# A change to a kernel

A Trainium2 kernel in raw Bass. Each change is traced through the code before it is run; then its result is given, and at the end why.

## The inputs

From the reference program:

~~~python
D_MODEL = 1024
BATCH = 1
SEQ = 2048
DEPTH = 1
GRID_W = 64
CTX_LEN = 256
MLA_HEADS = 8
MLA_Q_RANK = 256
MLA_KV_RANK = 128
MLA_NOPE = 64
MLA_ROPE = 32
MLA_V = 64
RET_HEADS = 8
RET_DK = 64
RET_DV = 64
RET_CHUNK = 128
N_EXPERTS = 16
EC_CAPACITY = 2
D_EXPERT = 768
Q_BLOCK = 128
ROPE_BASE = 10000.0
EPS = 1e-6
MIX_WIDTH = MLA_HEADS * MLA_V + RET_HEADS * RET_DV
IN_SIZES = (MLA_Q_RANK, MLA_KV_RANK, MLA_ROPE, RET_HEADS * RET_DK, RET_HEADS * RET_DK, RET_HEADS * RET_DV, RET_HEADS * RET_DV)
IN_SPLITS = tuple(int(s) for s in np.cumsum(IN_SIZES)[:-1])
D_IN = int(sum(IN_SIZES))
kernel_name = 'hybrid_mla_retention_ec_dit'
_drawn_inputs = setup_inputs
def setup_inputs(seed: int = 0) -> dict:
    key = jax.random.key(seed)
    ks = jax.random.split(key, 24)
    f32 = jnp.float32
    def nrm(k, shape, scale):
        return jax.random.normal(k, shape, f32) * scale
    def gain(k, shape):
        return 1.0 + 0.05 * jax.random.normal(k, shape, f32)
    L = DEPTH
    head_exp = 5.0 + jnp.arange(RET_HEADS, dtype=f32)
    return {
        'x': nrm(ks[0], (BATCH, SEQ, D_MODEL), 1.0),
        'c': nrm(ks[1], (BATCH, D_MODEL), 1.0),
        'ctx': nrm(ks[2], (BATCH, CTX_LEN, D_MODEL), 1.0),
        'c_ctx': nrm(ks[3], (D_MODEL,), 1.0),
        'w_ada': nrm(ks[4], (L, D_MODEL, 6 * D_MODEL), 0.5 * D_MODEL ** -0.5),
        'b_ada': nrm(ks[5], (L, 6 * D_MODEL), 0.02),
        'g_norm_mix': gain(ks[6], (L, D_MODEL)),
        'g_norm_ffn': gain(ks[7], (L, D_MODEL)),
        'w_in': nrm(ks[8], (L, D_MODEL, D_IN), D_MODEL ** -0.5),
        'g_q_lora': gain(ks[9], (L, MLA_Q_RANK)),
        'g_kv_lora': gain(ks[10], (L, MLA_KV_RANK)),
        'w_uq': nrm(ks[11], (L, MLA_Q_RANK, MLA_HEADS * (MLA_NOPE + MLA_ROPE)), MLA_Q_RANK ** -0.5),
        'w_ukv': nrm(ks[12], (L, MLA_KV_RANK, MLA_HEADS * (MLA_NOPE + MLA_V)), MLA_KV_RANK ** -0.5),
        'ret_exp_fwd': head_exp + 0.1 * jax.random.normal(ks[13], (L, RET_HEADS), f32),
        'ret_exp_bwd': head_exp + 0.1 * jax.random.normal(ks[14], (L, RET_HEADS), f32),
        'g_ret': gain(ks[15], (L, RET_HEADS * RET_DV)),
        'w_o': nrm(ks[16], (L, MIX_WIDTH, D_MODEL), MIX_WIDTH ** -0.5),
        'w_router': nrm(ks[17], (L, D_MODEL, N_EXPERTS), D_MODEL ** -0.5),
        'w_exp_gate': nrm(ks[18], (L, N_EXPERTS, D_MODEL, D_EXPERT), D_MODEL ** -0.5),
        'w_exp_up': nrm(ks[19], (L, N_EXPERTS, D_MODEL, D_EXPERT), D_MODEL ** -0.5),
        'w_exp_down': nrm(ks[20], (L, N_EXPERTS, D_EXPERT, D_MODEL), D_EXPERT ** -0.5),
        'g_final': gain(ks[21], (D_MODEL,)),
    }
def setup_inputs(seed=0):
    import zlib
    import numpy as np
    out = dict(_drawn_inputs(seed))
    spreads = {}
    factors = {'b_ada': 2.959,
     'g_norm_mix': 3.78,
     'g_norm_ffn': 4.962,
     'g_q_lora': 8.0,
     'g_kv_lora': 8.0,
     'w_uq': 3.123,
     'g_ret': 7.226}
    for name, (base, spread) in spreads.items():
        noise = np.random.default_rng([zlib.crc32(name.encode()), seed]).standard_normal(out[name].shape)
        drawn = base * np.exp(spread * noise) if base else spread * noise
        out[name] = __import__('jax').numpy.asarray(drawn.astype(out[name].dtype))
    for name, factor in factors.items():
        out[name] = (out[name] * factor).astype(out[name].dtype)
    return out
~~~

## The kernel

This version passes the check below. Parts that the changes do not touch are left out, as marked.

~~~python
import concourse.bass as bass
from concourse import mybir
from contextlib import ExitStack, contextmanager
F32 = mybir.dt.float32
U32 = mybir.dt.uint32
ALU = mybir.AluOpType
ACT = mybir.ActivationFunctionType
AX = mybir.AxisListType
P = 128
D = 1024
KD = D // P
SEQ, CTX = 2048, 256
TC, TM = CTX // P, SEQ // P
T = TC + TM
TOK = T * P
H = 8
NOPE, ROPE, DV = 64, 32, 64
DQ = NOPE + ROPE
QR, KVR = 256, 128
LAT = QR + KVR + ROPE
RW = 512
IN_PARTS = (slice(0, LAT), slice(LAT, LAT + RW), slice(LAT + RW, LAT + 2 * RW))
GRID_W = 64
ROPE_BASE = 10000.0
EPS = 1e-6
E, CAP, FE = 16, 2 * SEQ // 16, 768
# ... lines 27 to 31 left out
class Signal:
    def __init__(self, sem, per=1, lead=2, unit=1, start=None):
        self.sem, self.per, self.lead, self.unit = sem, per, lead, unit
        self.start = lead * per * unit if start is None else start
    def again(self, turns, per, unit=1):
        return Signal(self.sem, per, lead=0, unit=unit, start=self.value(turns - 1))
# ... lines 38 to 40 left out
    def wait(self, eng, turn, k=None):
        eng.wait_ge(self.sem, self.value(turn, k))
# ... lines 43 to 45 left out
class ParitySignal:
    def __init__(self, nc, ctx, name, n=1):
        self.n = n
        self.sems = [ctx.enter_context(nc.semaphore(f"{name}_{x}")) for x in ("even", "odd")]
    def wait(self, eng, turn, u):
        eng.wait_ge(self.sems[u], turn * (16 * self.n) + (2 - u) * 16 * self.n)
def signals(nc, ctx, stage, steps, dma=(), unprimed=()):
# ... lines 53 to 72 left out
class Settled:
    def __init__(self, nc, ctx):
        self.sem = ctx.enter_context(nc.semaphore("waits_settled"))
    def __call__(self, eng):
        eng.sem_inc(self.sem, 1)
def split_tensor(nc, ctx, name, shape):
    F32R = mybir.dt.float32r
    parts = ctx.enter_context(nc.sbuf_tensor(name, shape, F32R))
    size = 4
    for n in shape[1:]:
        size *= n
    whole = nc.alloc_sbuf_tensor_at(f"{name}_whole", shape, F32, offset=nc.sbuf_base - size)
    return parts, whole
# ... lines 86 to 101 left out
def load_project_weights(sp, ins, w, part, loaded):
    if part < 3:
        c = IN_PARTS[part]
        at = 0 if part == 0 else RW
        dst, src = w["in_whole"][:, 1, :, c], ins["w_in"][0].rearrange("(k p) n -> p k n", p=P)[:, :, c.start + at:c.stop + at]
    elif part == 3:
        dst, src = w["uq"][:, :, :], ins["w_uq"][0].rearrange("(k p) n -> p k n", p=P)
    else:
        ukv = ins["w_ukv"][0].rearrange("p (h c d) -> p h c d", h=H, c=2)
        dst, src = (w["k"], w["v"])[part - 4][:, :, :], ukv[:, :, part - 4, :]
    sp.dma_start(dst, src).then_inc(loaded[part + 1 if part < 3 else 0], 16)
def project(nc, ins, perm, scratch, weights, w_loaded, xt, rope, x_loaded, tables, sg, settled):
    with stage_semaphores(nc) as sem, ExitStack() as ctx:
        def sb(name, shape, dt=F32):
            return ctx.enter_context(nc.sbuf_tensor(name, shape, dt))
        w_in, w_uq, w_k, w_v = (weights[n] for n in ("in", "uq", "k", "v"))
# ... lines 118 to 125 left out
        krT = sb("kr_T", [ROPE, P])
        rterm = sb("ret_terms", [P, 2, RW])
        MW = 256
        MODS = 4 * D // MW
        mod_acc = sb("mod_sums", [P, MW])
# ... lines 131 to 134 left out
        w_qg = perm["w_qg"] = nc.alloc_sbuf_tensor_at("w_query_gate_whole", [P, 2, KD, RW], F32, offset=perm["w_qg_at"])
        mod_w = nc.alloc_sbuf_tensor_at("ada_rest", [P, 2, KD, MW], F32, offset=perm["w_qg_at"] + KD * RW * 4)
        hT, hT_whole = zip(*[split_tensor(nc, ctx, f"h_T{u}", [P, 2, KD, P]) for u in range(2)])
# ... lines 138 to 143 left out
        cos_m, sin_m = rope[:, :, 128:128 + ROPE], rope[:, :, 128 + ROPE:]
        rk, rv = (sb(f"ret_{n}_rows", [P, RW]) for n in "kv")
        kz = sb("k_zeta", [P, H, 2, 64])
        st = [sb(f"chunk_state{u}", [P, RW]) for u in range(2)]
        banks = [ctx.enter_context(nc.psum_tensor(f"bank{b}", [P, 512], F32)) for b in range(8)]
# ... lines 149 to 154 stand in the diff
        NCH = 4
        CW = 2 * D // NCH
        temps = [perm["w_qg_at"]]
# ... lines 158 to 174 left out
        acc = temp("decay_series", [P, 2 * H])
# ... lines 176 to 213 left out
        def _(sp):
            def load_x(row, u):
                sp.dma_start(xt[u][:, :], ins["x_all"][bass.ds(row, P), :]).then_inc(x_loaded.sems[u], 32)
            def load_tables(row, u):
                sp.dma_start(rope[:, u, :], ins["rope_tables"][bass.ds(row, P), :]).then_inc(tables.sems[u], 32)
            def store(t, ready, src, dst, stored):
# ... lines 220 to 228 stand in the diff
                sp.dma_start(mod_bias[0:1, u, :], ins["b_ada"][0:1, c]).then_inc(mod_loaded.sems[u], 32)
            def start_loads():
# ... lines 231 to 238 left out
                for r0, k, src in ((ROW_BADA, 48, ins["b_ada"]), (ROW_GMIX, 8, ins["g_norm_mix"]),
                                   (ROW_GFFN, 8, ins["g_norm_ffn"]), (ROW_GQ, 2, ins["g_q_lora"]),
                                   (ROW_GKV, 1, ins["g_kv_lora"])):
                    sp.dma_start(rows[r0:r0 + k, :], src.rearrange("o (j p) -> (o j) p", p=P)).then_inc(s_rows, 16)
# ... lines 243 to 253 left out
                for part in range(2, 6):
                    load_project_weights(sp, ins, weights, part, w_loaded)
            start_loads()
            sp.wait_ge(h_kept, 2)
            sp.dma_start(scratch["h"][0:P], kept).then_inc(sg["h_stored"].sem, 16)
            def turn(t, u, ahead, queries):
# ... lines 260 to 265 stand in the diff
                    load_x(row + 2 * P, u)
                if ahead:
# ... lines 268 to 270 left out
                    if queries:
                        sg["q_roped"].wait(sp, t - TC - 1)
                        settled(sp)
                    load_tables(row + P, 1 - u)
                if t0 == 1:
# ... lines 276 to 287 stand in the diff
                    sp.sem_inc(h_kept, 1)
                if ahead:
                    store(t + 1, "hT", hT_whole[1 - u][:, 1, :, :], scratch["h"][bass.ds(row + P, P)], "h_stored")
                store(t, "latT", krT[:, :], scratch["kT"][4, 0:ROPE, at], "kr_stored")
# ... lines 292 to 299 stand in the diff
                    sp.wait_ge(zero_state, 1)
                sg["state"].wait(sp, t - 1)
                settled(sp)
                store(t, "u_back", st[u][:, :], scratch["state"][at, :], "state_stored")
# ... lines 304 to 306 left out
            for n in ("kr_stored", "k_stored", "v_stored", "rk_stored", "rv_stored", "h_stored", "state_stored"):
                sg[n].wait(sp, T - 1)
            sg["q_stored"].wait(sp, TM - 1)
            sg["mod_stored"].wait(sp, MODS - 1)
        def xT(pe, t, u):
            sg["x_normed"].wait(pe, t)
            if not (isinstance(t, int) and t < TC + 2):
                sg["qT_rows"].wait(pe, t - TC - 2, 1)
# ... lines 315 to 423 left out
        def _(act):
# ... lines 425 to 449 left out
            def round_h(t, u):
                sg["z_psum"].wait(act, t - 2)
                for g in range(2):
                    k = slice(4 * g, 4 * g + 4)
                    sg["hT"].wait(act, t, 2 * g + 2)
                    act.activation(hT[u][:, 0, k, :], hT_whole[u][:, 1, k, :], ACT.Copy).then_inc(sg["h_rounded"].sem, 1)
# ... lines 456 to 537 left out
        def _(dve):
# ... lines 539 to 549 left out
                    dve.tensor_tensor(o, banks[5 + g][:, :].rearrange("p (k n) -> p k n", k=4), last(sc, P), ALU.mult).then_inc(sg["hT"].sem, 1)
                    sg["hT"].wait(dve, t, 2 * g + 1)
                    dve.tensor_tensor(o, o, last(sh, P), ALU.add).then_inc(sg["hT"].sem, 1)
            def rest(t, u):
# ... lines 554 to 560 left out
                    dve.tensor_tensor(hT[u][:, 1, k, :], hT_whole[u][:, 1, k, :], hT[u][:, 0, k, :].bitcast(F32), ALU.subtract).then_inc(sg["h_rest"].sem, 1)
            def rope_ret(t, u, bank, dst, scale, sig, stored):
                src = halves(banks[bank][:, :])
# ... lines 564 to 579 left out
                                             ALU.mult, ALU.add).then_inc(sg["mod_sums"].sem, 1)
# ... lines 581 to 677 left out
            def fold_modulation():
# ... lines 679 to 684 left out
                for w, t0, t1 in ((1, 0, TC), (0, TC, T)):
                    dve.tensor_copy(perm["tile_scale"][:, t0:t1, :], mid(perm["modcols"][:, w, 8:16], t1 - t0)).then_inc(s_fold, 1)
                    dve.tensor_copy(perm["tile_shift"][:, t0:t1, :], mid(perm["modcols"][:, w, 0:8], t1 - t0)).then_inc(s_fold, 1)
# ... lines 688 to 703 left out
            rest(0, 0)
            dve.wait_ge(s_dec_a, 14)
            dve.memset(st[0][0:64, :], 0.0).then_inc(zero_state, 1)
            dve.memset(mod_bias[:, :, :], 0.0).then_inc(zero_state, 1)
            dve.wait_ge(zero_state, 2)
# ... lines 709 to 715 stand in the diff
        F32R = mybir.dt.float32r
        w_hi = sb("w_query_gate_hi", [P, 2, KD, RW], F32R)
# ... lines 718 to 723 stand in the diff
        rk = [sb(f"chunk_k{u}", [P, RW]) for u in range(2)]
        rv = [sb(f"chunk_v{u}", [P, RW]) for u in range(2)]
        back = [sb(f"chunk_back{u}", [P, RW]) for u in range(2)]
        rq = sb("chunk_q", [P, RW])
        gate = sb("chunk_gate", [P, RW])
# ... lines 729 to 742 left out
        gret = sb("g_ret_rows", [P, RW])
        banks = [ctx.enter_context(nc.psum_tensor(f"rbank{b}", [P, 512], F32)) for b in range(8)]
# ... lines 745 to 751 stand in the diff
        b = slice(64, P)
        def heads(ap):
# ... lines 754 to 760 left out
        def _(sp):
            def load_h(row, u):
                sp.dma_start(hT_whole[u][:, 1, :, :], scratch["h"][bass.ds(row, P)]).then_inc(h_loaded.sems[u], 32)
                sp.dma_start(rope[:, u, :], ins["rope_tables"][bass.ds(row, P), :]).then_inc(h_loaded.sems[u], 32)
            def load_k(row, u):
                sp.dma_start(rk[u][:, :], scratch["rk"][bass.ds(row, P), :]).then_inc(kb_loaded.sems[u], 32)
            def load_back(row, u):
                sp.dma_start(back[u][b, :], scratch["state"][bass.ds(row + 64, 64), :]).then_inc(kb_loaded.sems[u], 32)
# ... lines 769 to 781 stand in the diff
            first_carry.wait(sp, 0, 2)
            load_back(top, 1)
            def turn(r, u, first, ahead):
                row = (T - 3) * P - r * P
                if ahead == 2:
# ... lines 787 to 794 left out
                    load_k(row, u)
                    load_back(row + P, u)
# ... lines 797 to 802 stand in the diff
            pool.memset(power[:, :], -0.5).then_inc(power_set.sem, 1)
            power_set.wait(pool, 0)
# ... lines 805 to 826 left out
            power_of(TM - 1)
        @block.tensor
        def _(pe):
            def z(r, u, bank, part, first):
                for k in range(KD):
# ... lines 832 to 842 stand in the diff
                sg["gate"].wait(pe, r - 1)
                z(r, u, 1, 1, first)
# ... lines 845 to 899 left out
        def _(act):
            def evacuate_kq(r):
                sg["s_psum"].wait(act, r - 1)
                for bank, dst in ((0, kTs), (1, qTs)):
                    sg["chunk_T"].wait(act, r, bank + 1)
                    act.activation(dst[:, :, :].rearrange("p a n -> p (a n)"), banks[2 + bank][:, :], ACT.Copy).then_inc(sg["chunk_kqT"].sem, 1)
# ... lines 906 to 914 left out
            def store(r):
                sg["y_T"].wait(act, r)
                act.activation(mixT[:, :, bass.ds((TM - 1) * P - r * P, P)], banks[7][:, :].rearrange("p (a n) -> p a n", a=4), ACT.Copy).then_inc(sg["mix_stored"].sem, 1)
            def round_h(r, u):
                h_loaded.wait(act, r, u)
                sg["z_psum"].wait(act, r - 2)
                act.activation(hT[u][:, 0, :, :], hT_whole[u][:, 1, :, :], ACT.Copy).then_inc(sg["h_rounded"].sem, 1)
# ... lines 922 to 925 left out
            def turn(r, u, first, ahead):
# ... lines 927 to 931 left out
                    store(r - 1)
                if ahead == 2:
# ... lines 934 to 945 stand in the diff
            store(TM - 1)
        @block.vector
        def _(dve):
            def split(part):
                for k in range(KD):
                    w_rounded.wait(dve, 0, part * KD + k + 1)
                    dve.tensor_tensor(w_lo[:, part, k, :], w_whole[:, part, k, :], w_hi[:, part, k, :].bitcast(F32), ALU.subtract).then_inc(w_rest.sem, 1)
            def rest_h(r, u):
                sg["h_rounded"].wait(dve, r)
                dve.tensor_tensor(hT[u][:, 1, :, :], hT_whole[u][:, 1, :, :], hT[u][:, 0, :, :].bitcast(F32), ALU.subtract).then_inc(sg["h_rest"].sem, 1)
            def rope_q(r, u):
                sig = sg["ret_q"]
                h_loaded.wait(dve, r, u)
                sg["z_psum"].wait(dve, r, 1)
                src = heads(banks[0][:, :])
                x, y = (heads(rterm[:, j, :]) for j in range(2))
                dve.tensor_tensor(x, src, mid(cos_r[:, u, :], H), ALU.mult).then_inc(sig.sem, 1)
                for half in range(2):
                    o = slice(half * 32, half * 32 + 32)
                    s = slice(32 - half * 32, 64 - half * 32)
                    dve.tensor_tensor(y[:, :, o], src[:, :, s], mid(sin_r[:, u, o], H), ALU.mult).then_inc(sig.sem, 1)
# ... lines 967 to 1009 left out
            def turn(r, u, first, ahead):
# ... lines 1011 to 1016 left out
                    next_carry(r + 1, 1 - u)
                if ahead == 2:
# ... lines 1019 to 1029 stand in the diff
            context_loaded.wait(dve, 0)
            dve.tensor_tensor(carry[0][b, :], btmp[b, :], back[1][b, :], ALU.add).then_inc(first_carry.sem, 1)
            first_carry.wait(dve, 0, 2)
            dve.sem_inc(sg["carry"].sem, 1)
            carry_decayed(0, 0)
# ... lines 1035 to 1040 stand in the diff
    "y_psum": 1, "y_mean": 1, "y_centred": 1, "y_squared": 1, "y_var": 3, "y_rows": 2, "y_T": 1, "mix_stored": 1,
    "carry": 1, "b_decayed": 1,
# ... lines 1043 to 1055 stand in the diff
            self.sums = places.enter_context(nc.sbuf_tensor("first_sums", [2 * H, P], F32))
            self.end = nc.sbuf_base
        self.x_loaded, self.att_loaded = ParitySignal(nc, ctx, "x_again_loaded"), ParitySignal(nc, ctx, "att_tile_loaded")
        self.inv_loaded = ParitySignal(nc, ctx, "att_inverse_loaded", 2)
        self.sums_loaded = ctx.enter_context(nc.semaphore("att_sums_moved"))
    def place(self, n):
        return slice(n % 2 * 512, n % 2 * 512 + 512), slice(n // 2 * 4, n // 2 * 4 + 4)
    def load_w_o(self, sp, g):
        for n in (2 * g, 2 * g + 1):
            c, k = self.place(n)
            sp.dma_start(self.w_o_whole[:, 1, k, c], self.ins["w_o"][0].rearrange("(k p) n -> p k n", p=P)[:, k, c]).then_inc(self.w_loaded[n].sem, 16)
    def load_x(self, sp, row, u):
        sp.dma_start(self.xt[u][:, :], self.ins["x_all"][bass.ds(row, P), :]).then_inc(self.x_loaded.sems[u], 32)
    def load_att(self, sp, token, u):
        sp.dma_start(self.mt_whole[u][:, 1, 0:self.KH, :], self.scratch["attT"].rearrange("(k p) n -> p k n", p=P)[:, :, bass.ds(token, P)]).then_inc(self.att_loaded.sems[u], 32)
    def load_inverse(self, sp, src, token, u):
        for w in range(2):
            heads = src.rearrange("(o k w) n -> w o k n", o=1, w=2)[w, :, :, bass.ds(token, P)]
            sp.dma_start(self.inv[u][64 * w:64 * w + 64, :, :], heads.to_broadcast([64, self.KH, P])).then_inc(self.inv_loaded.sems[u], 32)
# ... lines 1075 to 1089 left out
    def round_w_o(self, act, n):
        c, k = self.place(n)
        act.wait_ge(self.w_loaded[n].sem, self.w_loaded[n].start + 16)
# ... lines 1093 to 1110 left out
    def rest_mix(self, pool, m):
        for n, whole in self.tile_parts(m):
# ... lines 1113 to 1119 stand in the diff
    BLOCKS = H * NB
    G = 3
    GROUPS = T // G
    PAIRS = T // 2
    HELD = 8
    PAIRS_LATER = [n for n in range(1, PAIRS - 1) if n != HELD // 2]
# ... lines 1126 to 1156 stand in the diff
                turn(b // (2 * NB), b % (2 * NB), b, b < BLOCKS - 1)
        THIRD = TOK // 3
        def thirds(u, n):
            c = slice(n * THIRD, (n + 1) * THIRD)
            return (kT[u], k_whole[u], c), (qT[u], q_whole[u], slice(c.start, min(c.stop, SEQ)))
# ... lines 1162 to 1178 left out
        def _(sp):
            def load_kq(head, u):
                for dst, src in ((k_whole[u][0:NOPE, 1, :], scratch["kT_heads"][bass.ds(head, 1), :, :].rearrange("o d n -> (o d) n")),
                                 (k_whole[u][NOPE:DQ, 1, :], scratch["krT"]),
                                 (q_whole[u][:, 1, :], scratch["qT"][bass.ds(head, 1), :, CTX:].rearrange("o d n -> (o d) n"))):
                    sp.dma_start(dst, src).then_inc(kq_loaded.sems[u], 32)
            def load_v(head, u):
                v = scratch["v"].rearrange("(t p) (h d) -> p t h d", p=P, h=H)[:, :, bass.ds(head, 1), :].rearrange("p t o d -> p t (o d)")
                sp.dma_start(v1[u][:, :, :], v).then_inc(v_loaded.sems[u], 32)
            def store(head, n, b):
                sg["raw"].wait(sp, b)
                settled(sp)
                for half in range(2):
                    q = n * QB + half * HB
# ... lines 1193 to 1201 stand in the diff
                if j == NB - 2 and final_pair(pair):
                    sg["s_psum"].wait(sp, b + 1)
# ... lines 1204 to 1221 left out
        def _(pool):
            def split(head, u, n):
                for i, (x, whole, c) in enumerate(thirds(u, n)):
                    sg["rounded"].wait(pool, head, 2 * n + i + 1)
                    pool.tensor_tensor(x[:, 1, c], whole[:, 1, c], x[:, 0, c].bitcast(F32), ALU.subtract).then_inc(sg["rest"].sem, 1)
            def turn(pair, j, b, more):
# ... lines 1228 to 1233 left out
                pool.tensor_tensor(a[:, :, :], p[:, 0:G, :], p[:, G:2 * G, :], ALU.add).then_inc(sg["summed"].sem, 1)
# ... lines 1235 to 1243 left out
        def _(pe):
# ... lines 1245 to 1287 left out
            def turn(pair, j, b, more):
                nxt = (j + 1) % (2 * NB)
                u, nu = j // NB % 2, nxt // NB % 2
                if more:
                    if nxt % NB == 0:
                        head_ready(pair * 2 + 1 if nxt == NB else pair * 2 + 2, nu)
                    for kt in range(T):
                        score(nu, nxt % NB, b + 1, kt)
# ... lines 1296 to 1302 stand in the diff
                        m = weighted(u, j, b, g, range(2, G))
                    else:
                        m = weighted(u, j, b, g)
# ... lines 1306 to 1314 stand in the diff
            pe.wait_ge(ones_set, 1)
            v_loaded.wait(pe, 0, 0)
            loop(pe, turn)
            ps, p = banks[5 + (BLOCKS - 1) % 2], sc[(BLOCKS - 1) % 2]
            for kt in range(T):
# ... lines 1320 to 1324 left out
        def _(act):
            def split(head, u, n):
                kq_loaded.wait(act, head, u)
                for x, whole, c in thirds(u, n):
                    act.activation(x[:, 0, c], whole[:, 1, c], ACT.Copy).then_inc(sg["rounded"].sem, 1)
            def copy_scores(j, b, first, end):
                for kt in range(first, end):
                    if kt % G == 0:
                        sg["summed"].wait(act, b - 2, max(kt // G, 1))
                    sg["s_psum"].wait(act, b, kt + 1)
                    act.activation(sc[j % 2][:, kt, :], banks[S_BANKS[kt % 4]][:, :], ACT.Copy).then_inc(sg["scores"].sem, 1)
# ... lines 1336 to 1372 left out
        def _(dve):
# ... lines 1374 to 1376 left out
                    dve.tensor_tensor(x[:, 1, c], whole[:, 1, c], x[:, 0, c].bitcast(F32), ALU.subtract).then_inc(sg["rest"].sem, 1)
# ... lines 1378 to 1403 left out
            def shift(j, b, g):
                x = sc[j % 2][:, g * G:(g + 1) * G, :]
                sg["max_psum"].wait(dve, b)
                dve.tensor_tensor(x, x, mid(banks[4], G), ALU.subtract).then_inc(sg["shifted"].sem, 1)
# ... lines 1408 to 1427 left out
ATTENTION_STEPS = {"rounded": 6, "rest": 6, "s_psum": 18, "scores": 18, "max_keys": 10, "max_T": 1, "max_rep": 1,
                   "max_psum": 1, "shifted": 6, "probs": 6, "out_psum": 1, "out_stored": 3}
ATTENTION_STEPS_AGAIN = {"summed": ("q_psum", 5), "valued": ("q_rows", 1), "raw": ("q_roped", 1)}
ATTENTION_DMAS = ("out_stored",)
def mix_out(nc, ins, perm, scratch, sg, first, settled):
# ... lines 1433 to 1440 stand in the diff
        xn = sb("x2_normed", [P, D])
        xs = sb("x2_scaled", [P, D])
        ffn_rows = sb("ffn_rows", [P, 2, D])
        g_ffn = sb("g_ffn_rows", [P, D])
        ga1 = sb("ga1_rows", [P, D])
# ... lines 1446 to 1451 left out
        banks = [ctx.enter_context(nc.psum_tensor(f"obank{b}", [P, 512], F32)) for b in range(7)]
        x_loaded, att_loaded, inv_loaded = first.x_loaded, first.att_loaded, first.inv_loaded
        r_loaded = ctx.enter_context(nc.semaphore("w_router_loaded"))
# ... lines 1455 to 1461 stand in the diff
            for u in range(2):
                turn(u, u, u, True)
            for m in range(2, TM):
                turn(m, m % 2, 2, m < TM - 2)
        @block.sync
        def _(sp):
            sp.dma_start(all_sums[:, :], scratch["att_sum"].rearrange("h (t n) -> (h t) n", n=P)).then_inc(first.sums_loaded, 16)
            sp.dma_start(ga1[:, :], scratch["mod_rows"][:, 0:D].partition_broadcast(P)).then_inc(r_loaded, 16)
            sp.dma_start(ffn_rows[:, :, :].rearrange("p j d -> p (j d)"), scratch["mod_rows"][:, D:3 * D].partition_broadcast(P)).then_inc(r_loaded, 16)
# ... lines 1471 to 1476 left out
            def turn(m, u, behind, ahead):
# ... lines 1478 to 1486 left out
                sp.dma_start(scratch["acc"][bass.ds(m * P, P), :], x2[u][:, :]).then_inc(sg["x2_stored"].sem, 16)
# ... lines 1488 to 1491 left out
                sp.dma_start(scratch["xn2"][bass.ds(m * P, P), :], xn[:, :]).then_inc(sg["xn_stored"].sem, 16)
# ... lines 1493 to 1641 left out
def experts(nc, ins, perm, scratch, out, sg, d_loaded, settled):
    Y_BANKS = (3, 4, 5, 2)
    BITS = 30
    with ExitStack() as ctx:
        def sb(name, shape, dt=F32):
            return ctx.enter_context(nc.sbuf_tensor(name, shape, dt))
        BF16 = mybir.dt.bfloat16
        F32R = mybir.dt.float32r
        M = TM
# ... lines 1651 to 1691 left out
        rest = sb("gate_rest", [P, E, M])
# ... lines 1693 to 1709 left out
        banks = [ctx.enter_context(nc.psum_tensor(f"ebank{b}", [P, 512], F32)) for b in range(8)]
# ... lines 1711 to 2214 left out
def program(nc, ins, out, stages=9, dbg=None):
    with ExitStack() as ctx:
        def sb(name, shape, dt=F32):
            return ctx.enter_context(nc.sbuf_tensor(name, shape, dt))
        def dram(name, shape):
            return nc.dram_tensor(name, shape, F32).ap()
        perm = {
            "ident": sb("ident", [P, P]),
            "eps": sb("eps", [P, 1]),
            "cols": sb("shared_cols", [P, N_SHARED_ROWS]),
            "modcols": sb("mod_cols", [P, 2, 16]),
            "csilu": sb("ada_csilu", [P, KD, 2]),
            "ones": sb("ones_column", [P, 1]),
        }
        scratch = {
            "qT": dram("scratch_qT", [H, DQ, TOK]),
            "kT": dram("scratch_kT", [5, P, TOK]),
            "mod_rows": dram("scratch_mod_rows", [1, 4 * D]),
            "attT": dram("scratch_attT", [H * DV, SEQ]),
            "att_inv": dram("scratch_att_inv", [H, SEQ]),
# ... lines 2235 to 2246 left out
        mix_at = (nc.sbuf_usable_end - KD // 2 * SEQ * 4) // 32 * 32
# ... lines 2248 to 2250 left out
        reten = signals(nc, ctx, "ret", RETENTION_STEPS)
        atten = signals(nc, ctx, "att", ATTENTION_STEPS, ATTENTION_DMAS)
        settled = Settled(nc, ctx)
        perm["w_qg_loaded"] = [ctx.enter_context(nc.semaphore(f"w_{n}_loaded")) for n in ("query", "gate")]
# ... lines 2255 to 2260 stand in the diff
            perm["zeta"] = msb("zeta", [P, 2 * H])
            perm["xi"] = msb("xi", [P, 2 * H])
            perm["dchunk"] = msb("decay_chunk", [P, H])
            perm["decay"] = msb("decay_T", [P, H, P])
            perm["tile_scale"] = msb("tile_scale", [P, T, KD])
            perm["tile_shift"] = msb("tile_shift", [P, T, KD])
            with ExitStack() as projection:
                weights = {n: projection.enter_context(nc.sbuf_tensor(f"w_{n}_sb", shape, F32)) for n, shape in
                           (("uq", [P, 2, H * DQ]), ("k", [P, H, NOPE]), ("v", [P, H, DV]))}
                weights["in"], weights["in_whole"] = split_tensor(nc, projection, "w_in_sb", [P, 2, KD, LAT + 2 * RW])
                w_loaded = [projection.enter_context(nc.semaphore(f"proj_weights_loaded{n}")) for n in range(4)]
                xt = [projection.enter_context(nc.sbuf_tensor(f"x_tile{u}", [P, D], F32)) for u in range(2)]
                rope = projection.enter_context(nc.sbuf_tensor("rope_rows", [P, 2, 2 * 64 + 2 * ROPE], F32))
                x_loaded, tables = (ParitySignal(nc, projection, n) for n in ("x_loaded", "tables_loaded"))
                project(nc, ins, perm, scratch, weights, w_loaded, xt, rope, x_loaded, tables, proj, settled)
            if stages >= 2:
# ... lines 2277 to 2290 stand in the diff
            d_loaded = [proj[old].again(T, 1) for old in PROJECT_DMAS[:6]]
            experts(nc, ins, perm, scratch, out, expt, d_loaded, settled)
        if dbg is not None:
            with nc.semaphore("dbgs") as ds_, nc.Block() as blk:
# ... lines 2295 to 2301 left out
def shape_constants():
# ... lines 2303 to 2309 left out
    def rope(dim):
# ... lines 2311 to 2313 left out
        row, col = (n // GRID_W).astype(np.float32), (n % GRID_W).astype(np.float32)
# ... lines 2315 to 2333 left out
def kernel(**inputs):
# ... lines 2335 to 2340 left out
    ins = {n[3:]: nc.dram_tensor(n, a.shape, mybir.dt.from_np(a.dtype), kind="ExternalInput").ap()
# ... lines 2342 to 2346 left out
~~~

## The check

Each version is built for the chip and then run in the instruction-level simulator with its race detector on. The run must end, and the outputs must be finite and agree with the reference within bounds. A version can fail by a data race, a semaphore race, a deadlock, NaN or inf, wrong values, a read of memory that it has not written, or a refusal by the build. The simulator fills memory that was never written with NaN and refuses most reads of bytes that still belong to an earlier tile.

## Change 1, to the kernel above

~~~diff
--- before.py
+++ after.py
@@ -149,6 +149,8 @@
         mod_loaded = ParitySignal(nc, ctx, "ada_rest_loaded", 2)
         zero_state = sem("zero_state")
         h_kept = sem("first_h_kept")
+        perm["last_h"] = hT
+        assert KD * MW == KD // 2 * RW and (T - 2) % 2 == 0
         kept = kz[:, :, :, :].rearrange("p h w d -> p (h w d)").rearrange("p (k n) -> p k n", k=KD)
         w_rounded = sem("w_in_rounded")
         w_rest = sem("w_in_rest")
@@ -220,9 +222,9 @@
                 sg[ready].wait(sp, t)
                 settled(sp)
                 sp.dma_start(dst, src).then_inc(sg[stored].sem, 16)
-            def load_query_gate(j):
+            def load_query_gate(j, k):
                 c = LAT + 3 * RW * j
-                sp.dma_start(w_qg[:, j, :, :], ins["w_in"][0].rearrange("(k p) n -> p k n", p=P)[:, :, c:c + RW]).then_inc(perm["w_qg_loaded"][j], 16)
+                sp.dma_start(w_qg[:, j, k, :], ins["w_in"][0].rearrange("(k p) n -> p k n", p=P)[:, k, c:c + RW]).then_inc(perm["w_qg_loaded"][j], 16)
             def load_mod(col, u):
                 c = bass.ds(col, MW)
                 sp.dma_start(mod_w[:, u, :, :], ins["w_ada"][0].rearrange("(p k) n -> p k n", k=KD)[:, :, c]).then_inc(mod_loaded.sems[u], 32)
@@ -260,6 +262,9 @@
                 t0 = t if isinstance(t, int) else None
                 row = t * P
                 at = bass.ds(row, P)
+                if t0 == T - 1:
+                    sg["mod_sums"].wait(sp, t - TC - 1)
+                    load_query_gate(1, slice(0, KD // 2))
                 if ahead == 2:
                     sg["x_normed"].wait(sp, t)
                     settled(sp)
@@ -276,12 +281,14 @@
                     sp.wait_ge(zero_state, 2)
                     for w in range(2):
                         load_mod(2 * D + w * MW, w)
-                    load_query_gate(0)
+                    load_query_gate(0, slice(0, KD))
                 if queries:
                     sg["mod_sums"].wait(sp, t - TC)
                     settled(sp)
                     if ahead == 2:
                         load_mod(t * MW + 2 * D, u)
+                    if t0 == T - 1:
+                        load_query_gate(1, slice(KD // 2, KD))
                 store(t, "ret_k", rk[:, :], scratch["rk"][at, :], "rk_stored")
                 if t0 == 0:
                     sg["h_stored"].wait(sp, 0)
@@ -292,8 +299,6 @@
                 store(t, "ret_v", rv[:, :], scratch["rv"][at, :], "rv_stored")
                 if queries:
                     store(t - TC, "mod_row", mod_row[:, :], scratch["mod_rows"][0:1, bass.ds(t * MW - TC * MW, MW)], "mod_stored")
-                if t0 == T - 1:
-                    load_query_gate(1)
                 store(t, "k_rows", k_sb[:, :, :], scratch["kT"][0:4, :, at].rearrange("a p n -> p a n"), "k_stored")
                 store(t, "v_rows", v_sb[:, :], scratch["v"][at, :], "v_stored")
                 if t0 == 0:
@@ -709,7 +714,7 @@
             for part in (1, 2):
                 rest_w(part)
             loop(dve, turn)
-def retention(nc, ins, perm, scratch, sg, once, settled):
+def retention(nc, ins, perm, scratch, sg, once, make_early, settled):
     with ExitStack() as ctx:
         def sb(name, shape, dt=F32):
             return ctx.enter_context(nc.sbuf_tensor(name, shape, dt))
@@ -718,6 +723,9 @@
         w_lo = nc.alloc_sbuf_tensor_at("w_query_gate_lo", [P, 2, KD, RW], F32R, offset=perm["w_qg_at"])
         w_whole = perm["w_qg"]
         hT, hT_whole = zip(*[split_tensor(nc, ctx, f"chunk_h_T{u}", [P, 2, KD, P]) for u in range(2)])
+        last_h = perm["last_h"]
+        def h_parts(r):
+            return hT[r % 2] if r > 1 else last_h[1 - r]
         rope = sb("chunk_rope_rows", [P, 2, 2 * 64 + 2 * ROPE])
         cos_r, sin_r = rope[:, :, 0:64], rope[:, :, 64:128]
         rterm = sb("q_terms", [P, 2, RW])
@@ -745,7 +753,8 @@
         h_loaded, kb_loaded, vs_loaded = (ParitySignal(nc, ctx, n, 2) for n in ("chunk_h_loaded", "chunk_k_loaded", "chunk_v_loaded"))
         gret_loaded, power_set, context_loaded, first_carry, w_rounded, w_rest = (
             once[n] for n in ("g_ret_loaded", "power_set", "context_loaded", "first_carry", "w_rounded", "w_rest"))
-        assert nc.sbuf_base <= perm["w_qg_at"], (nc.sbuf_base, perm["w_qg_at"])
+        early = make_early(nc.sbuf_base)
+        assert early.end <= perm["w_qg_at"], (early.end, perm["w_qg_at"])
         assert perm["w_qg_at"] + KD * 2 * RW * 4 <= perm["mix_at"], (perm["w_qg_at"], perm["mix_at"])
         block = ctx.enter_context(nc.Block())
         mixT = perm["mixT"]
@@ -769,13 +778,16 @@
             def load_v(row, u):
                 sp.dma_start(rv[u][:, :], scratch["rv"][bass.ds(row, P), :]).then_inc(vs_loaded.sems[u], 32)
                 sp.dma_start(carry[u][0:64, :], scratch["state"][bass.ds(row, 64), :]).then_inc(vs_loaded.sems[u], 32)
+            def load_rope(row, u):
+                for c in (slice(0, 2 * 64), slice(2 * 64, 2 * 64 + 2 * ROPE)):
+                    sp.dma_start(rope[:, u, c], ins["rope_tables"][bass.ds(row, P), c]).then_inc(h_loaded.sems[u], 32)
             top = (T - 1) * P
-            load_h(top, 0)
+            load_rope(top, 0)
             load_back(P, 0)
             sp.dma_start(back[1][b, :], scratch["state"][64:128, :]).then_inc(context_loaded.sem, 16)
             load_k(top, 0)
             load_v(top, 0)
-            load_h(top - P, 1)
+            load_rope(top - P, 1)
             load_k(top - P, 1)
             load_v(top - P, 1)
             sp.dma_start(gret[:, :], ins["g_ret"].partition_broadcast(P)).then_inc(gret_loaded.sem, 16)
@@ -797,6 +809,8 @@
                     sg["y_psum"].wait(sp, r)
                     settled(sp)
                     load_v(row, u)
+                if r == TM - 3:
+                    early.load(sp)
             loop(sp, turn)
         @block.gpsimd
         def _(pool):
@@ -832,11 +846,12 @@
                     if first:
                         w_rest.wait(pe, 0, part * KD + k + 1)
                     for i, (hp, wp) in enumerate(((0, w_hi), (0, w_lo), (1, w_hi))):
-                        m = pe.matmul(banks[bank][:, :], hT[u][:, hp, k, :], wp[:, part, k, :],
+                        m = pe.matmul(banks[bank][:, :], h_parts(r)[:, hp, k, :], wp[:, part, k, :],
                                       start=(k == 0 and i == 0), stop=(k == KD - 1 and i == 2))
                 m.then_inc(sg["z_psum"].sem, 1)
             def z_query(r, u, first=False):
-                sg["h_rest"].wait(pe, r)
+                if r > 1:
+                    sg["h_rest"].wait(pe, r)
                 sg["ret_q"].wait(pe, r - 1)
                 z(r, u, 0, 0, first)
             def z_gate(r, u, first=False):
@@ -934,12 +949,11 @@
                     round_h(r + 2, u)
                 if ahead:
                     gate_exp(r + 1)
-            round_h(0, 0)
+            act.sem_inc(sg["h_rounded"].sem, 2)
             for part in range(2):
-                act.wait_ge(perm["w_qg_loaded"][part], 16)
+                act.wait_ge(perm["w_qg_loaded"][part], 16 + 16 * part)
                 for k in range(KD):
                     act.activation(w_hi[:, part, k, :], w_whole[:, part, k, :], ACT.Copy).then_inc(w_rounded.sem, 1)
-            round_h(1, 1)
             gate_exp(0)
             loop(act, turn)
             square(TM - 1)
@@ -1019,11 +1033,10 @@
                     rest_h(r + 2, u)
                 if ahead:
                     gate_rows(r + 1)
-            rest_h(0, 0)
+            dve.sem_inc(sg["h_rest"].sem, 2)
             split(0)
             split(1)
             rope_q(0, 0)
-            rest_h(1, 1)
             kb_loaded.wait(dve, 0, 0)
             dve.tensor_tensor(heads(btmp[b, :]), heads(back[0][b, :]), last(perm["dchunk"][b, :], 64), ALU.mult).then_inc(first_carry.sem, 1)
             first_carry.wait(dve, 0, 1)
@@ -1035,6 +1048,7 @@
             gate_rows(0)
             loop(dve, turn)
             out_rows(TM - 1)
+        return early
 RETENTION_STEPS = {
     "h_rounded": 1, "h_rest": 1, "z_psum": 2, "ret_q": 4, "gate_exp": 1, "gate": 3,
     "chunk_T": 4, "q_xi": 2, "gate_gain": 1, "chunk_kqT": 2, "chunk_qxT": 2, "s_psum": 2, "scores_decayed": 2,
@@ -1043,13 +1057,30 @@
 }
 RETENTION_ONCE = {"power_set": ("mod_row", 1), "first_carry": ("mod_psum", 2), "w_rounded": ("h_rounded", 16), "w_rest": ("h_rest", 16)}
 RETENTION_ONCE_DMAS = {"g_ret_loaded": "q_stored", "context_loaded": "state_stored"}
+class HeadEarly:
+    def __init__(self, nc, ctx, scratch, free_from):
+        self.scratch = scratch
+        self.at = free_from - TOK * 4
+        F32R = mybir.dt.float32r
+        self.kT, self.k_whole = (nc.alloc_sbuf_tensor_at(f"head_kT0{n}", [DQ, 2, TOK], dt, offset=self.at) for n, dt in (("", F32R), ("_whole", F32)))
+        q_at = self.at + 2 * TOK * 4
+        self.qT, self.q_whole = (nc.alloc_sbuf_tensor_at(f"head_qT0{n}", [DQ, 2, SEQ], dt, offset=q_at) for n, dt in (("", F32R), ("_whole", F32)))
+        self.end = free_from + TOK * 4 + 2 * SEQ * 4
+        self.kq_loaded = ParitySignal(nc, ctx, "head_kq_loaded", 3)
+    def load(self, sp):
+        for dst, src in ((self.k_whole[0:NOPE, 1, :], self.scratch["kT_heads"][bass.ds(0, 1), :, :].rearrange("o d n -> (o d) n")),
+                         (self.k_whole[NOPE:DQ, 1, :], self.scratch["krT"]),
+                         (self.q_whole[:, 1, :], self.scratch["qT"][bass.ds(0, 1), :, CTX:].rearrange("o d n -> (o d) n"))):
+            sp.dma_start(dst, src).then_inc(self.kq_loaded.sems[0], 32)
 class MixFirst:
-    def __init__(self, nc, ctx, ins, perm, scratch, sg, w_loaded, settled):
+    def __init__(self, nc, ctx, ins, perm, scratch, sg, w_loaded, raw_at, settled):
         KH = KD // 2
         self.ins, self.perm, self.scratch, self.sg, self.w_loaded, self.settled, self.KH = ins, perm, scratch, sg, w_loaded, settled, KH
         with ExitStack() as places:
+            places.enter_context(nc.sbuf_tensor("below_readied", [P, (raw_at - KD * D * 4 - nc.sbuf_base) // 4], F32))
             self.at = nc.sbuf_base
             self.w_o, self.w_o_whole = split_tensor(nc, places, "w_o_sb", [P, 2, KD, D])
+            self.raw_end = nc.sbuf_base
             self.mt, self.mt_whole = zip(*[split_tensor(nc, places, f"mix_tile{u}", [P, 2, KD, P]) for u in range(2)])
             self.xt = [places.enter_context(nc.sbuf_tensor(f"x_again{u}", [P, D], F32)) for u in range(2)]
             self.inv = [places.enter_context(nc.sbuf_tensor(f"att_inverse{u}", [P, KH, P], F32)) for u in range(2)]
@@ -1113,7 +1144,7 @@
             k = slice(n * self.KH, (n + 1) * self.KH)
             self.sg["mix_rounded"].wait(pool, m, n + 1)
             pool.tensor_tensor(self.mt[m % 2][:, 1, k, :], whole, self.mt[m % 2][:, 0, k, :].bitcast(F32), ALU.subtract).then_inc(self.sg["mix_rest"].sem, 1)
-def attention(nc, ins, perm, scratch, sg, first, settled):
+def attention(nc, perm, scratch, sg, early, first, settled):
     NB, QB = SEQ // 512, 512
     HB = QB // 2
     S_BANKS = (0, 1, 2, 7)
@@ -1126,31 +1157,32 @@
     with ExitStack() as ctx:
         def sb(name, shape, dt=F32):
             return ctx.enter_context(nc.sbuf_tensor(name, shape, dt))
-        at = nc.sbuf_base
+        sc1 = sb("scores1", [P, T, QB])
+        qT1, q_whole1 = split_tensor(nc, ctx, "head_qT1", [DQ, 2, SEQ])
+        acc = [sb(f"prob_sums{u}", [P, G, QB]) for u in range(2)]
+        sb("below_w_o", [P, (first.at - nc.sbuf_base) // 4])
         kT1, k_whole1 = split_tensor(nc, ctx, "head_kT1", [DQ, 2, TOK])
         v1 = [sb(f"head_v{u}", [P, T, DV]) for u in range(2)]
         mx = sb("score_max", [P, QB])
         mq = sb("max_cols", [P, 4])
         o_sb = sb("out_and_sums", [P, HB + P])
         ones = sb("ones_32", [P, 32])
-        sb("below_w_o", [P, (at + 2 * KD * D * 4 // 2 - nc.sbuf_base) // 4])
-        kT0, k_whole0 = split_tensor(nc, ctx, "head_kT0", [DQ, 2, TOK])
-        qT0, q_whole0 = split_tensor(nc, ctx, "head_qT0", [DQ, 2, SEQ])
+        sb("below_early", [P, (early.at - nc.sbuf_base) // 4])
+        kT0, k_whole0, qT0, q_whole0 = early.kT, early.k_whole, early.qT, early.q_whole
+        sb("early_heads", [P, 2 * TOK + 2 * SEQ])
+        held_end = nc.sbuf_base
         sc0 = sb("scores0", [P, T, QB])
-        held_end = nc.sbuf_base
-        sc1 = sb("scores1", [P, T, QB])
-        qT1, q_whole1 = split_tensor(nc, ctx, "head_qT1", [DQ, 2, SEQ])
+        free_end = nc.sbuf_base
         kT, k_whole, qT, q_whole, sc = (kT0, kT1), (k_whole0, k_whole1), (qT0, qT1), (q_whole0, q_whole1), (sc0, sc1)
-        acc = [sb(f"prob_sums{u}", [P, G, QB]) for u in range(2)]
         held = ctx.enter_context(nc.psum_tensor("score_banks", [P, 2, QB], F32))
         low = [held[:, 0, :], held[:, 1, :], ctx.enter_context(nc.psum_tensor("abank2", [P, 512], F32))]
         mx_psum = ctx.enter_context(nc.psum_tensor("max_bank", [P, 2, QB], F32))
         banks = [*low, mx_psum[:, 0, :], mx_psum[:, 1, :],
                  *[ctx.enter_context(nc.psum_tensor(f"abank{b}", [P, 512], F32)) for b in range(5, 8)]]
-        kq_loaded, v_loaded = ParitySignal(nc, ctx, "head_kq_loaded", 3), ParitySignal(nc, ctx, "head_v_loaded")
+        kq_loaded, v_loaded = early.kq_loaded, ParitySignal(nc, ctx, "head_v_loaded")
         ones_set = ctx.enter_context(nc.semaphore("ones_set"))
         assert nc.sbuf_base <= perm["mix_at"], (nc.sbuf_base, perm["mix_at"])
-        assert first.at == at and first.end <= held_end
+        assert first.at + KD * D * 4 == early.at and first.raw_end <= held_end and first.end <= free_end
         block = ctx.enter_context(nc.Block())
         def loop(eng, turn):
             for b in range(BLOCKS):
@@ -1193,9 +1225,9 @@
                     sp.dma_start(scratch["attT"][bass.ds(head * DV, DV), q:q + HB], o_sb[64 * half:64 * half + 64, 0:HB]).then_inc(sg["out_stored"].sem, 16)
                 q = scratch["att_sum"][bass.ds(head, 1), n * QB:(n + 1) * QB].rearrange("o (c n) -> (o c) n", c=4)
                 sp.dma_start(q, o_sb[0:P:32, HB:]).then_inc(sg["out_stored"].sem, 16)
-            for u in range(2):
-                load_kq(u, u)
-                load_v(u, u)
+            load_v(0, 0)
+            load_kq(1, 1)
+            load_v(1, 1)
             def turn(pair, j, b, more):
                 if has_before(pair, j):
                     store(pair * 2 + ((j - 1) // NB), (j - 1) % NB, b - 1)
@@ -1296,7 +1328,7 @@
                         if kt == HELD + 3 and has_before(pair, j):
                             prob_sum((j - 1) % 2, b - 1)
                 for g in range(GROUPS):
-                    if more and g == 3:
+                    if more and g == 4:
                         max_rows(b + 1)
                         weighted(u, j, b, g, range(2))
                         max_spread(b + 1)
@@ -1306,9 +1338,10 @@
                     if not more and g == 0:
                         prob_sum((j - 1) % 2, b - 1)
                 m.then_inc(sg["valued"].sem, 1)
-            sg["rounded"].wait(pe, 0)
-            sg["rest"].wait(pe, 0)
             for kt in range(T):
+                if kt % (T // 3) == 0:
+                    sg["rounded"].wait(pe, 0, 2 * (kt * 3 // T) + 2)
+                    sg["rest"].wait(pe, 0, 2 * (kt * 3 // T) + 2)
                 score(0, 0, 0, kt)
             max_rows(0)
             max_spread(0)
@@ -1433,8 +1466,6 @@
     with ExitStack() as ctx:
         def sb(name, shape, dt=F32):
             return ctx.enter_context(nc.sbuf_tensor(name, shape, dt))
-        assert nc.sbuf_base == first.at
-        sb("readied", [P, (first.end - first.at) // 4])
         w_o, mt, mt_whole, xt, inv, KH = first.w_o, first.mt, first.mt_whole, first.xt, first.inv, first.KH
         w_r = sb("w_router_sb", [P, KD, E])
         x2 = [sb(f"x2_tile{u}", [P, D]) for u in range(2)]
@@ -1455,7 +1486,7 @@
         power = sb("x2_minus_half", [P, 1])
         power_set = ctx.enter_context(nc.semaphore("x2_minus_half_set"))
         ffn_folded = ctx.enter_context(nc.semaphore("ffn_rows_folded"))
-        assert nc.sbuf_base <= perm["mix_at"], nc.sbuf_base
+        assert nc.sbuf_base <= first.at and first.end <= perm["mix_at"], (nc.sbuf_base, first.at)
         block = ctx.enter_context(nc.Block())
         aff, mixT = perm["aff"], perm["mixT"]
         def loop(eng, turn):
@@ -2255,6 +2286,7 @@
         mixo = signals(nc, ctx, "mix", MIX_OUT_STEPS, MIX_OUT_DMAS)
         expt = signals(nc, ctx, "exp", EXPERT_STEPS, EXPERT_DMAS, unprimed=EXPERT_DMAS)
         prime_all(nc, [proj, reten, atten, mixo, expt])
+        bridge = ctx.enter_context(ExitStack())
         with ExitStack() as mixer:
             def msb(name, shape):
                 return mixer.enter_context(nc.sbuf_tensor(name, shape, F32))
@@ -2277,14 +2309,14 @@
                 turns = {"state_stored": T, "h_rounded": T, "h_rest": T}
                 once = {n: proj[old].again(turns.get(old, TM), per) for n, (old, per) in RETENTION_ONCE.items()}
                 once.update({n: proj[old].again(turns.get(old, TM), 1, 16) for n, old in RETENTION_ONCE_DMAS.items()})
-                retention(nc, ins, perm, scratch, reten, once, settled)
+                early = retention(nc, ins, perm, scratch, reten, once, lambda at: HeadEarly(nc, bridge, scratch, at), settled)
         perm["aff"] = sb("affinities", [P, E, TM])
-        with ExitStack() as bridge:
+        with bridge:
             mixo.update({n: proj[old].again(T, per) for n, (old, per) in MIX_OUT_STEPS_AGAIN.items()})
             w_o_loaded = [proj[old].again(T, 1) for old in ("z_latent", "k_psum", "v_psum", "u_psum")]
-            first = MixFirst(nc, bridge, ins, perm, scratch, mixo, w_o_loaded, settled)
+            first = MixFirst(nc, bridge, ins, perm, scratch, mixo, w_o_loaded, early.at, settled)
             atten.update({n: proj[old].again(TM, per) for n, (old, per) in ATTENTION_STEPS_AGAIN.items()})
-            attention(nc, ins, perm, scratch, atten, first, settled)
+            attention(nc, perm, scratch, atten, early, first, settled)
             mix_out(nc, ins, perm, scratch, mixo, first, settled)
         if stages >= 5:
             expt.update({n: proj[old].again(T, per) for n, (old, per) in EXPERT_STEPS_AGAIN.items()})
~~~

### Trace

1. The hunks in order.
- Project sets `perm["last_h"] = hT` and asserts `KD * MW == KD // 2 * RW`.
- `load_query_gate(j, k)` now loads a range of k. The gate half is loaded in two pieces at t = 17.
- Retention reads project's `hT` for r = 0 and 1, loads rope but no h for them, and calls `make_early`.
- SP gains `early.load` at r = 13. ACT and DVE replace two rounds and two rests with `sem_inc(..., 2)`. ACT waits `16 + 16 * part`.
- `HeadEarly` places head 0's kT/qT. `MixFirst` is placed relative to `early.at`.
- Attention's layout is reordered, head 0's key and query load is dropped, group 3 becomes 4, and PE's first waits are partial.
- Mix_out drops its `readied` tensor. `program` opens `bridge` earlier.

2. Gate weights over `mod_w`. `w_qg` is 2*8*512*4 = 32768 B. `mod_w` starts 16384 B in, and each u half is 8*256*4 = 8192 B. So `mod_w[:, 0]` is `w_qg[:, 1, 0:4]` and `mod_w[:, 1]` is `w_qg[:, 1, 4:8]`; the assert holds, 2048 == 2048. Is the first half overwritten too soon? At t = 17 SP waits `mod_sums` for turn 14, the last user of buffer 0 (t = 16). The last `load_mod` under `ahead == 2` is at t = 15, bringing n = 15 into buffer 1. The second half waits for `mod_sums` turn 15. DVE had waited for each earlier load, so both writes are ordered after the older DMAs as well.

3. Count on `w_qg_loaded[1]`: two DMAs of 16 give 32, and ACT waits 16 + 16*1 = 32. Only the full sum is awaited. Part 0 stays one DMA and 16. The first new load lacks `settled(sp)`, but its wait sits directly before it on SP, as for `zero_state` at t = 1.

4. Which tile does `h_parts` give? r = 0 is token tile 17, held in `hT[1]`: `last_h[1 - 0]`. r = 1 is tile 16, `last_h[0]`. Both parts keep the hi/rest layout that z expects, and PE already consumed these parts in project, so their writers are ordered before PE. No later project turn rewrites them. If r were a loop register, `r > 1` would break; lines 754 to 760 are left out. The mix and attention loops printed are Python ranges.

5. Do retention's tensors cover `last_h`? Those on the stack and `early` end at or below `w_qg_at` by the assert; `w_lo` is placed at `w_qg_at` itself, over `w_qg`. `mod_acc` is declared before and `hT` after the `w_qg` placement, which suggests that `hT` lies above `w_qg`; lines 131 to 134 are left out. Could it reach into `mixT`? `mixT` is first written by `store(0)`, after `y_T(0)`. The PE lines that place z(1) before that transpose are hidden, yet z for r + 1 is the ahead work of turn r. This stays a residual risk, with no contradiction in the printed lines.

6. `h_loaded`: `load_rope` issues two DMAs of 32, giving 64 on each parity. Turn 0, u = 0 waits 0 + 2*32 = 64; turn 1, u = 1 waits 32 + 32 = 64. The columns 0:128 and 128:192 cover the 192-wide row. The removed ACT wait on turns 0 and 1 leaves `rope_q` on DVE waiting for the same count.

7. `h_rounded` and `h_rest`: priming 2 plus the new 2 equals the former total after turns 0 and 1. `rest_h(2)` waits for 5, so it needs ACT's real round of turn 2. PE skips `h_rest` for r = 0 and 1 only and still waits `w_rest` on its first pass. `round_h(2)` waits for h_loaded turn 2, and buffer 0 has had no earlier reader in retention.

8. `HeadEarly` in bytes from F = `free_from`. k hi is F-9216..F and k whole is F..F+9216. q hi ends at F+17408 and q whole at F+25600. The load at r = 13 writes only the index-1 parts, all at or above F and below `w_qg_at`, where retention holds nothing. Its k hi part overlaps live retention tensors but is written only in attention. The sources were stored in project, whose SP waits for the k, kr and q stores. Three DMAs of 32 give 96; ACT's wait for turn 0 is 2*48 = 96.

9. `MixFirst`: `w_o` starts at `early.at`-32768, with its index-1 half at `early.at`..+32768, below `held_end` = +34816. The rest (16384 + 8192 + 4096 + 512 = 29184) ends at +61952, under +71680. That is the same relative overlay over kT0, qT0 and sc0 as before. Under `w_o` hi lie kT1 18432, v1 9216, mx 2048 and small ones, about 31.4 KB of 32768. sc1, qT1 and acc take 65536 below `first.at`. Whether F is large enough depends on retention lines 729 to 742, which are left out, so the total cannot be formed.

10. PE's partial waits: kt = 0, 6, 12 wait k = 2, 4, 6. A third is 768 keys = 6 tiles, and query block 0 (512) lies in third 0, so two increments suffice if they come in order. ACT alone increments `rounded`, k then q. Could `rest` come from both pool and DVE for head 0? Both have a split that increments it. Which one is called at the start is hidden. A separate DVE helper suggests that DVE does all of head 0; a mixed assignment would make k = 2 ambiguous. This is the riskiest point.

11. Group 3 to 4: `max_rows(b + 1)` goes one group later, after weighted 3. It would hang if `probs` for group 3 or 4 needed the maximum of b + 1 through ACT's or DVE's order. Those orders are in left-out lines. Scores for b + 1 are all issued before the groups, so the maximum's inputs do not depend on the move.

12. Mix_out buffers now lie below `first.at`, over sc1 and part of qT1, which are dead once attention's block ends. The assert bounds them. `bridge` holds only semaphores before `aff` is allocated, so the SBUF stack order is kept. Dropping `ins` from attention fits its printed lines.

13. Weighing: no printed line yields a fault. The riskiest new access is PE's first score after `rest` k = 2, closed by in-order increments if one engine splits head 0. Next are `last_h` surviving into retention, then space. The forecast is a pass, with a race as the main alternative.

Verdict before the run: it passes the check (chance of passing: 73 in 100).

### Result

The version passed the check.

## Why change 1 passed

A near version read memory that it had not written, or went out of bounds:

~~~text
RuntimeError: Attempt to read data for sbuf tensor head_kT0_whole_9087 (id: 137) accessed memory that's potentially conflicting with
  - early_kT_5805 (line 1064, 
~~~

From that version to this one:

~~~diff
--- before.py
+++ after.py
@@ -1062,12 +1062,14 @@
         self.scratch = scratch
         self.at = free_from - TOK * 4
-        self.k = nc.alloc_sbuf_tensor_at("early_kT", [DQ, TOK], F32, offset=free_from)
-        self.q = nc.alloc_sbuf_tensor_at("early_qT", [DQ, SEQ], F32, offset=free_from + TOK * 4 + SEQ * 4)
+        F32R = mybir.dt.float32r
+        self.kT, self.k_whole = (nc.alloc_sbuf_tensor_at(f"head_kT0{n}", [DQ, 2, TOK], dt, offset=self.at) for n, dt in (("", F32R), ("_whole", F32)))
+        q_at = self.at + 2 * TOK * 4
+        self.qT, self.q_whole = (nc.alloc_sbuf_tensor_at(f"head_qT0{n}", [DQ, 2, SEQ], dt, offset=q_at) for n, dt in (("", F32R), ("_whole", F32)))
         self.end = free_from + TOK * 4 + 2 * SEQ * 4
         self.kq_loaded = ParitySignal(nc, ctx, "head_kq_loaded", 3)
     def load(self, sp):
-        for dst, src in ((self.k[0:NOPE, :], self.scratch["kT_heads"][bass.ds(0, 1), :, :].rearrange("o d n -> (o d) n")),
-                         (self.k[NOPE:DQ, :], self.scratch["krT"]),
-                         (self.q[:, :], self.scratch["qT"][bass.ds(0, 1), :, CTX:].rearrange("o d n -> (o d) n"))):
+        for dst, src in ((self.k_whole[0:NOPE, 1, :], self.scratch["kT_heads"][bass.ds(0, 1), :, :].rearrange("o d n -> (o d) n")),
+                         (self.k_whole[NOPE:DQ, 1, :], self.scratch["krT"]),
+                         (self.q_whole[:, 1, :], self.scratch["qT"][bass.ds(0, 1), :, CTX:].rearrange("o d n -> (o d) n"))):
             sp.dma_start(dst, src).then_inc(self.kq_loaded.sems[0], 32)
 class MixFirst:
@@ -1167,6 +1169,6 @@
         ones = sb("ones_32", [P, 32])
         sb("below_early", [P, (early.at - nc.sbuf_base) // 4])
-        kT0, k_whole0 = split_tensor(nc, ctx, "head_kT0", [DQ, 2, TOK])
-        qT0, q_whole0 = split_tensor(nc, ctx, "head_qT0", [DQ, 2, SEQ])
+        kT0, k_whole0, qT0, q_whole0 = early.kT, early.k_whole, early.qT, early.q_whole
+        sb("early_heads", [P, 2 * TOK + 2 * SEQ])
         held_end = nc.sbuf_base
         sc0 = sb("scores0", [P, T, QB])
~~~

The fragile place is the hand-over of head 0's keys and queries from retention to attention. SP fills them by `early.load(sp)` while retention runs; attention reads them later, with its own load of them removed. The passing version writes through `self.k_whole[0:NOPE, 1, :]`, `self.k_whole[NOPE:DQ, 1, :]` and `self.q_whole[:, 1, :]`, and attention reads the same tensor objects by `kT0, k_whole0, qT0, q_whole0 = early.kT, early.k_whole, early.qT, early.q_whole`.

The near version loaded the same bytes. `early_kT` stood at `free_from`, which is index 1 of a [DQ, 2, TOK] tensor placed 9216 bytes lower. `early_qT` stood at `free_from` + 17408, index 1 of the query tensor. Attention then made new tensors there with `split_tensor`. The message names a read of `head_kT0_whole` that conflicts with `early_kT`: bytes written under one tensor, read under a later one. The deciding rule comes from the check's statement and this message: most reads, under a later tensor, of bytes that still belong to an earlier tensor are refused.

`early_heads` only reserves the range on the allocation stack; no printed line accesses it. The order is kept by `kq_loaded = early.kq_loaded`: three DMAs of 32 give the 96 that ACT awaits.

On a chip. No chip run of this version is shown, and a pass in the simulator leaves that open.

The trace in hindsight. Steps 8 and 9 settled most: the addresses, the count of 96 and the overlays all recount correctly. Step 8 nevertheless stopped at addresses and semaphores; it did not test that head 0 is written and read through the same tensor objects, the point on which the near version failed. The pass settles, for the simulator, the doubts of step 5 (whether `last_h` survives), step 9 (space), step 10 (who increments `rest` for head 0) and step 11 (group 3 to 4). All four rested on left-out lines, and step 10's "suggests that DVE does all of head 0" was a guess. The same holds of step 4's loop type. The trace's riskiest point was therefore not where the near version broke.

To carry over. When a load moves into an earlier stage and a later stage reads it in place, check besides address, extent and semaphore count that the reader uses the very tensor object the writer filled, since this checker refused a new tensor over the same bytes.
